# A change to a kernel

A Trainium2 kernel in raw Bass. Each change is traced through the code before it is run; then its result is given, and at the end why.

## The inputs

From the reference program:

~~~python
D_MODEL = 1024
BATCH = 1
SEQ = 256
DEPTH = 1
CONV_CH = 512
CONV_WIDTH = 31
N_HEADS = 8
HEAD_DIM = 64
ATTN_W = N_HEADS * HEAD_DIM
MOBA_BLOCK = 256
MOBA_TOPK = 3
Q_CHUNK = 128
N_EXPERTS = 32
TOP_K = 4
D_FF = D_MODEL
SWIGLU_LIMIT = 7.0
SWIGLU_ALPHA = 1.702
MOE_ROWS = 256
N_IN = 2 * CONV_CH + 3 * ATTN_W + 2 * D_MODEL
EPS = 1e-6
kernel_name = "hybrid_conformer_moba_moe_block"
_drawn_inputs = setup_inputs
def setup_inputs(seed: int = 0) -> dict:
    key = jax.random.key(seed)
    ks = jax.random.split(key, 20)
    L, D, C, A, E, F = DEPTH, D_MODEL, CONV_CH, ATTN_W, N_EXPERTS, D_FF
    n = jax.random.normal
    f32 = jnp.float32
    return {
        "x": n(ks[0], (BATCH, SEQ, D), f32),
        "norm1_g": 1.0 + 0.01 * n(ks[1], (L, D), f32),
        "w_in": n(ks[2], (L, D, N_IN), f32) * D ** -0.5,
        "b_gates": 0.01 * n(ks[3], (L, 2 * D), f32),
        "conv_dw": n(ks[4], (L, CONV_WIDTH, C), f32) * CONV_WIDTH ** -0.5,
        "conv_dw_b": 0.01 * n(ks[5], (L, C), f32),
        "conv_ln_g": 1.0 + 0.01 * n(ks[6], (L, C), f32),
        "conv_ln_b": 0.01 * n(ks[7], (L, C), f32),
        "w_conv_out": n(ks[8], (L, C, D), f32) * C ** -0.5,
        "q_norm_g": 1.0 + 0.01 * n(ks[9], (L, HEAD_DIM), f32),
        "k_norm_g": 1.0 + 0.01 * n(ks[10], (L, HEAD_DIM), f32),
        "w_attn_out": n(ks[11], (L, A, D), f32) * A ** -0.5,
        "w_out": n(ks[12], (L, D, D), f32) * D ** -0.5,
        "norm2_g": 1.0 + 0.01 * n(ks[13], (L, D), f32),
        "w_router": n(ks[14], (L, D, E), f32) * D ** -0.5,
        "b_router": 0.01 * n(ks[15], (L, E), f32),
        "w_up_gate": n(ks[16], (L, E, D, 2 * F), f32) * D ** -0.5,
        "b_up_gate": 0.01 * n(ks[17], (L, E, 2 * F), f32),
        "w_down": n(ks[18], (L, E, F, D), f32) * F ** -0.5,
        "b_down": 0.01 * n(ks[19], (L, E, D), f32),
    }
def setup_inputs(seed=0):
    import zlib
    import numpy as np
    out = dict(_drawn_inputs(seed))
    spreads = {}
    factors = {'norm1_g': 2.987,
     'b_gates': 8.0,
     'conv_dw_b': 8.72,
     'conv_ln_g': 68.217,
     'conv_ln_b': 76.35,
     'q_norm_g': 22.674,
     'k_norm_g': 8.0,
     'b_router': 10.332,
     'b_up_gate': 25.768,
     'b_down': 95.153,
     'norm2_g': 12.052}
    for name, (base, spread) in spreads.items():
        noise = np.random.default_rng([zlib.crc32(name.encode()), seed]).standard_normal(out[name].shape)
        drawn = base * np.exp(spread * noise) if base else spread * noise
        out[name] = __import__('jax').numpy.asarray(drawn.astype(out[name].dtype))
    for name, factor in factors.items():
        out[name] = (out[name] * factor).astype(out[name].dtype)
    return out
~~~

## The kernel

This version passes the check below. Parts that the changes do not touch are left out, as marked.

~~~python
import concourse.bass as bass
from concourse import mybir
from contextlib import ExitStack
F32 = mybir.dt.float32
F32R = mybir.dt.float32r
I32 = mybir.dt.int32
U32 = mybir.dt.uint32
ALU = mybir.AluOpType
ACT = mybir.ActivationFunctionType
AX = mybir.AxisListType
P = 128
T = 256
MT = T // P
D = 1024
KD = D // P
CC = 512
KC = CC // P
TAPS = 31
HEADS = 8
HD = 64
E = 32
TOPK = 4
FF = 1024
LIMIT = 7.0
ALPHA = 1.702
EPS = 1e-6
SLOTS = 32
REP = P // SLOTS
WIDE = 64
MAX_TILES = T // SLOTS
ITEMS = TOPK * T // SLOTS + E
T_FIRST, T_EXPERT, T_TILE, T_ORDER = 0, E + 1, E + 1 + ITEMS, E + 1 + 2 * ITEMS
TABLE = T_ORDER + E
WIDE_FIRST, WIDE_EVERY = 7, 4
GROUPS = 9
UPS = 2
DOWNS = 1
DOWNK = KD // DOWNS
UPK = KD // UPS
FAR = 1e30
def hybrid_block(nc, x, norm1_g, w_in, b_gates, conv_dw, conv_dw_b, conv_ln_g, conv_ln_b, w_conv_out,
# ... lines 42 to 44 left out
    with ctx:
        def sb(name, shape, dt=F32):
            return ctx.enter_context(nc.sbuf_tensor(name, shape, dt))
        def sem(name):
            return ctx.enter_context(nc.semaphore(name))
        def sb_placed(name, columns):
            t = sb(name, [P, columns])
            return t, nc.sbuf_base - 4 * columns
        UP_EVEN, EVEN_AT = sb_placed("up_even", KD * 2 * FF)
        UP_ODD, ODD_AT = sb_placed("up_odd", KD * 2 * FF)
        DOWN_EVEN, DOWN_AT = sb_placed("down_even", KD * D)
        DOWN_ODD, ODD_DOWN_AT = sb_placed("down_odd", KD * D)
        up = [r[:, :].rearrange("p (k n) -> p k n", k=KD) for r in (UP_EVEN, UP_ODD)]
        down = [r[:, :].rearrange("p (k n) -> p k n", k=KD) for r in (DOWN_EVEN, DOWN_ODD)]
        REG_U, REG_E = DOWN_ODD[:, 0:2048], DOWN_ODD[:, 4096:8192]
        E_AT = ODD_DOWN_AT + 4 * 4096
        REG_H = sb("reg_h", [P, 2048])
        REG_M = sb("reg_m", [P, 1280])
        REG_R = sb("reg_r", [P, 1152])
        slots = [REG_E, DOWN_EVEN[:, 0:4096], DOWN_EVEN[:, 4096:8192]]
        def part(name, at, column, n):
            return nc.alloc_sbuf_tensor_at(name, [P, n], F32R, offset=at + 4 * column)
        w_lo = [part("w_lo0", E_AT, 0, 4096), part("w_lo1", DOWN_AT, 0, 4096), part("w_lo2", DOWN_AT, 4096, 4096)]
        w_hi = [part("w_hi0", EVEN_AT, 0, 4096), part("w_hi1", EVEN_AT, 4096, 4096)]
        u_r = [part(n, EVEN_AT, 8192 + 2048 * i, 2048)[:, :].rearrange("p (k t) -> p k t", k=KD)
               for i, n in enumerate(("u_hi", "u_lo"))]
# ... lines 71 to 74 left out
        def tmp(at, n, **kw):
            v = UP_ODD[:, at:at + n]
            return v.rearrange("p (a b) -> p a b", **kw) if kw else v
# ... lines 78 to 98 left out
        def features(m):
            return hx[:, m, :].rearrange("t (f k) -> t k f", k=KD)
# ... lines 101 to 108 left out
        ACT_A, ACT_B, ACT_C = [REG_M[:, 256 * i:256 * i + 256] for i in range(3)]
        actT = REG_R[:, 896:1152].rearrange("p (r s) -> p r s", r=KD)
        XT = REG_R[:, 0:KD * SLOTS].rearrange("p (k s) -> p k s", k=KD)
# ... lines 112 to 145 left out
        turn = REG_M[0:E, 561:561 + 1]
        before = REG_M[0:E, 562:562 + E]
        at_turn = REG_M[0:E, 594:594 + E + 1]
        exp_col = REG_M[0:E, 630:630 + 3]
# ... lines 150 to 163 left out
        bank = [ctx.enter_context(nc.psum_tensor(f"bank{i}", [P, 512], F32)) for i in range(8)]
        UP, ROWS, GA, YB = bank[0:4]
        def up_columns(a, k, q):
            return up[a][:, k, :].rearrange("p (g f) -> p g f", g=2)[:, :, 256 * q:256 * q + 256]
        S_BANKS, T_BANK, O_BANK = bank[4:6], bank[6], bank[7]
        PAR_BANK, RSTD_BANK = bank[4:6]
        acc = bank[4:8]
        def sems(names):
            return [sem(n) for n in names.split()]
        par_in, g1_in, small_in, bup_in, bdown_in, out_sem = sems("par_in g1_in small_in bup_in bdown_in out_sem")
        x_in = [sem(f"x_in{m}") for m in range(MT)]
# ... lines 175 to 182 left out
        ssx, rstd_ready, rstd_row, par_full, par_ready = sems("ssx rstd_ready rstd_row par_full par_ready")
        w_hi_ready, w_lo_ready, u_hi_ready, u_lo_ready = sems("w_hi_ready w_lo_ready u_hi_ready u_lo_ready")
        mix_hi, mix_lo, cv_hi, cv_lo, o_hi = sems("mix_hi mix_lo cv_hi cv_lo o_hi")
        q_copied, qk_std, rqk_ready, qk_scaled, qkT_full, qkT_ready = sems("q_copied qk_std rqk_ready qk_scaled qkT_full qkT_ready")
# ... lines 187 to 194 left out
        up_done = [sem(f"up_done{c}") for c in range(UPS)]
        down_done = [sem(f"down_done{c}") for c in range(DOWNS)]
        clip_ready, lin_ready, sigm_ready, act_ready, actT_ready = sems("clip_ready lin_ready sigm_ready act_ready actT_ready")
        y_high, y_ready, moe_step = sems("y_high y_ready moe_step")
        out_first, out_second = sems("out_first out_second")
        block = ctx.enter_context(nc.Block())
        win = w_in.rearrange("(p k) n -> p k n", k=KD)
        stream = [(win[:, :, 512 * i:512 * i + 512], slots[i % 3].rearrange("p (k n) -> p k n", k=KD))
                  for i in range(GROUPS)]
        ATT_W, CONV_W, OUT_W = GROUPS, GROUPS + 1, GROUPS + 2
        stream.append((w_attn_out.rearrange("(k p) n -> p k n", p=P),
                       slots[ATT_W % 3].rearrange("p (k n) -> p k n", k=KC)))
        stream.append((w_conv_out.rearrange("(k p) n -> p k n", p=P),
                       slots[CONV_W % 3].rearrange("p (k n) -> p k n", k=KC)))
        wout = w_out.rearrange("(k p) n -> p k n", p=P)
        for half in range(2):
            stream.append((wout[:, :, 512 * half:512 * half + 512],
                           slots[(OUT_W + half) % 3].rearrange("p (k n) -> p k n", k=KD)))
        def w_parts(i):
            k = stream[i][1].shape[1]
            return [t[:, :].rearrange("p (k n) -> p k n", k=k) for t in (w_hi[i % 2], w_lo[i % 3])]
        def half_cols(w, b):
            n = w.shape[2] // 2
            return w[:, :, b * n:(b + 1) * n]
        def arrived(eng, i):
            eng.wait_ge(slot_in[i % 3], 16 * (i // 3 + (1 if i % 3 else 0)))
        U_XT = 0
        U_G = U_XT + 4
        def group_use(i, b):
            b += 2 * i
            return U_G + b + (b > 15) + (b > 16)
        U_MEAN, U_VAR = U_G + 16, U_G + 18
        U_ATT = U_G + 2 * GROUPS + 2
        U_CONV = U_ATT + 4
        U_OUT = U_CONV + 4
        U_U2T = U_OUT + 4
        U_LOG = U_U2T + 4
        U_TAB = U_LOG + 1
        U_WIDE = U_TAB + 2
        U_GT = U_TAB + 3
        U_KEYS = U_TAB + 4
        U_TURN = U_TAB + 6
        U_ENDS = U_TAB + 8
        U_ITEMS = U_TAB + 10
        SCORES = 2
        EXPS = SCORES + 1
        LAST_USE = [group_use(i, 1) for i in range(GROUPS)] + [U_ATT + 3, U_CONV + 3, U_OUT + 1, U_OUT + 3]
        def full(eng, u):
            eng.wait_ge(bank_full[u % 4], u // 4 + 1)
        def freed(eng, u):
            eng.wait_ge(bank_free[u % 4], u // 4 + 1)
        def used(eng, i):
            full(eng, LAST_USE[i])
        @block.sync
        def _(sp):
            for m in range(MT):
                sp.dma_start(hx[:, m, :], x[m * P:(m + 1) * P, :]).then_inc(x_in[m], 16)
            def up_part(a, c, n):
                return (UP_EVEN, UP_ODD)[a][:, n * c:n * c + n]
            def down_part(a, c, n):
                return (DOWN_EVEN, DOWN_ODD)[a][:, n * c:n * c + n]
            def load_up(a, c, e):
                n = 4 * FF
                sp.dma_start(up_part(a, c, n), w_up_gate[e, :, :].rearrange("(p k) n -> p (k n)", k=KD)[:, n * c:n * c + n]
                             ).then_inc(up_in[a][c // 2], 16)
            def load_down(a, c, e):
                n = 2 * D
                sp.dma_start(down_part(a, c, n), w_down[e, :, :].rearrange("(p r) n -> p (r n)", r=KD)[:, n * c:n * c + n]
                             ).then_inc(down_in[a][0], 16)
            for i, (src, dst) in enumerate(stream):
                if i >= 3:
                    used(sp, i - 3)
                if i == 0:
# ... lines 268 to 271 left out
                    for r, src in ((28, q_norm_g), (29, k_norm_g)):
                        sp.dma_start(rows[r:r + 1, :].rearrange("r (h d) -> r h d", h=2),
                                     src.rearrange("(r h d) -> r h d", r=1, h=1).to_broadcast([1, 2, HD])).then_inc(par_in, 16)
                else:
                    sp.dma_start(dst, src).then_inc(slot_in[i % 3], 16)
                if i == 5:
# ... lines 278 to 292 left out
            load_up(1, 0, 1)
            used(sp, OUT_W)
            load_up(0, 1, 0)
            load_down(0, 2, 0)
            load_down(0, 3, 0)
            used(sp, OUT_W + 1)
            load_up(0, 0, 0)
            load_up(0, 2, 0)
# ... lines 301 to 305 left out
            def expert_of(t):
                return sp.value_load(cum[0:1, bass.ds(t + T_ORDER, 1)], min_val=0, max_val=E - 1)
            def items_before(t):
                return sp.value_load(cum[0:1, bass.ds(t + T_FIRST, 1)], min_val=1, max_val=ITEMS - 1)
            def fetch_up(a, e, items):
                n = UPK * 2 * FF
                for c in range(UPS):
                    sp.wait_ge(up_done[c], items)
                    sp.dma_start(up_part(a, c, n), w_up_gate[bass.ds(e, 1), :, :].rearrange("e (p k) n -> p (e k n)", k=KD)[:, n * c:n * c + n]
                                 ).then_inc(up_in[a][c], 16)
            def fetch_down(a, e, items):
                n = DOWNK * D
                for c in range(DOWNS):
                    sp.wait_ge(down_done[c], items)
                    sp.dma_start(down_part(a, c, n), w_down[bass.ds(e, 1), :, :].rearrange("e (p r) n -> p (e r n)", r=KD)[:, n * c:n * c + n]
                                 ).then_inc(down_in[a][c], 16)
# ... lines 322 to 334 left out
        def _(pool):
# ... lines 336 to 358 left out
            pool.wait_ge(expert_const, 2)
            nc.gpsimd.tensor_scalar(later[:], exp_col[:, 1:2], 2.0, None, ALU.is_ge).then_inc(expert_const, 1)
            nc.gpsimd.memset(steps_over[:], 1.0).then_inc(expert_const, 1)
            nc.gpsimd.memset(quarter_of[:], 0.0).then_inc(pool_step, 1)
# ... lines 363 to 370 left out
        def _(act):
            steps = [0]
            def step(ins):
                steps[0] += 1
                ins.then_inc(act_step, 1)
                act.wait_ge(act_step, steps[0])
            act.dma_start(g1c[:], norm1_g.rearrange("(p k) -> p k", k=KD)).then_inc(g1_in, 16)
            for r, src, n in ((16, conv_dw_b, 4), (20, conv_ln_g, 4), (24, conv_ln_b, 4)):
                act.dma_start(rows[r:r + n, :], src.rearrange("(r c) -> r c", c=P)).then_inc(par_in, 16)
            act.dma_start(g2c[:], norm2_g.rearrange("(p k) -> p k", k=KD)).then_inc(par_in, 16)
            act.wait_ge(pool_const, 1)
            step(nc.scalar.activation(st[:, 2:3], epst[:], ACT.Sqrt))
            for m in range(MT):
                act.wait_ge(x_in[m], 16)
                step(nc.scalar.activation(junk, hx[:, m, :], ACT.Square, accum_out=st[:, m:m + 1]))
            nc.scalar.activation(st[:, 2:4], st[:, 0:2], ACT.Sqrt, bias=epst[:], scale=1.0 / D).then_inc(ssx, 1)
            act.dma_start(brt[:], b_router.partition_broadcast(P)).then_inc(small_in, 16)
            act.dma_start(wr[:], w_router.rearrange("(p k) n -> p k n", k=KD)).then_inc(small_in, 16)
            for b in range(4):
                freed(act, U_XT + b)
            nc.scalar.activation(u_r[0], uT, ACT.Identity).then_inc(u_hi_ready, 1)
            def weights_high(i, b):
                if i == 0:
                    for c in range(4):
                        act.wait_ge(g0_in[c], 16)
                else:
                    arrived(act, i)
                nc.scalar.activation(half_cols(w_parts(i)[0], b), half_cols(stream[i][1], b), ACT.Identity).then_inc(w_hi_ready, 1)
            weights_high(0, 1)
            for b in range(2):
                weights_high(1, b)
            for b in range(2):
                u = U_G + b
                full(act, u)
                nc.scalar.activation(aT[:, 2 * b:2 * b + 2, :], bank[u % 4][:].rearrange("p (a b) -> p a b", a=2),
                                     ACT.Identity).then_inc(bank_free[u % 4], 1)
                weights_high(2, b)
            for b in range(2):
                u = U_G + 2 + b
                full(act, u)
                nc.scalar.activation(sq[:, 2 * b:2 * b + 2, :], bank[u % 4][:].rearrange("p (a b) -> p a b", a=2),
                                     ACT.Sigmoid).then_inc(bank_free[u % 4], 1)
                weights_high(3, b)
            for i, t in enumerate((qn, kn)):
                for m in range(MT):
                    u = U_G + 4 + 2 * i + m
                    full(act, u)
                    nc.scalar.activation(t[:, m, :], bank[u % 4][:], ACT.Identity).then_inc(q_copied, 1)
                    for h in range(HEADS):
                        c = i * 16 + m * 8 + h
                        o = m * 512 + h * HD
                        ins = nc.scalar.activation(junk[:, o:o + HD], bank[u % 4][:, h * HD:(h + 1) * HD],
                                                   ACT.Square, accum_out=ssqk[:, c:c + 1])
                    ins.then_inc(bank_free[u % 4], 1)
                    freed(act, u)
                    weights_high(4 + i, m)
            nc.scalar.activation(rqk[:], ssqk[:], ACT.Sqrt, bias=epst[:], scale=1.0 / HD).then_inc(qk_std, 1)
            for m in range(MT):
                u = U_G + 8 + m
                full(act, u)
                nc.scalar.activation(vv[:, m, :], bank[u % 4][:], ACT.Identity).then_inc(bank_free[u % 4], 1)
                weights_high(6, m)
            def gate_bank(b, func):
                u = group_use(5, b)
                full(act, u)
                for c in range(2):
                    k = 2 * b + c
                    ins = nc.scalar.activation(gates[:, k, :], bank[u % 4][:, c * T:(c + 1) * T], func, bias=bgc[:, k:k + 1])
                ins.then_inc(bank_free[u % 4], 1)
            for i in range(16):
                if i % 2 == 1 and i < 13:
                    gate_bank((i - 1) // 2, ACT.Identity)
                if i in (2, 4, 6, 8):
                    b = i // 2 - 1
                    weights_high(7 + b // 2, b % 2)
                if i == 12:
                    for b in range(2):
                        weights_high(ATT_W, b)
                h = i - EXPS
                if 0 <= h < HEADS:
                    act.wait_ge(nmx_ready, h + 1)
                    s = sc[h % 3]
                    nc.scalar.activation(s[:, 0:P], s[:, 0:P], ACT.Exp, bias=nmx[:, h % 2, 0:1], scale=HD ** -0.5,
# ... lines 454 to 457 left out
                if 0 <= h < HEADS:
                    act.wait_ge(rsm_ready, h + 1)
                    s = sc[h % 3]
                    nc.scalar.activation(s[:, 0:P], s[:, 0:P], ACT.Identity, scale=rsm[:, h % 2, 0:1]).then_inc(p_scaled, 1)
                    nc.scalar.activation(s[:, P:3 * P], s[:, P:3 * P], ACT.Identity, scale=rsm[:, h % 2, 1:2]).then_inc(p_scaled, 1)
                h = i - EXPS - 2
                if 0 <= h < HEADS:
# ... lines 465 to 467 left out
                    nc.scalar.activation(pT[h % 2], T_BANK[:, 0:384].rearrange("p (a b) -> p a b", a=3),
                                         ACT.Identity).then_inc(t_read, 1)
                c, odd = divmod(i - EXPS - 4, 2)
                if 0 <= c < KC and not odd:
                    act.wait_ge(pv_done, 2 * c + 2)
                    nc.scalar.activation(ao_r[0][:, c, :], O_BANK[:, 0:T], ACT.Identity).then_inc(o_hi, 1)
            for b in range(6):
                freed(act, group_use(5, b))
# ... lines 476 to 479 left out
            gate_bank(7, ACT.Sigmoid)
            weights_high(CONV_W, 0)
            act.wait_ge(z_ready, 1)
            nc.scalar.activation(sq, xc, ACT.Sigmoid).then_inc(sig_ready, 1)
            weights_high(CONV_W, 1)
            act.wait_ge(cT_ready, 1)
            nc.scalar.activation(cv_r[0], cv, ACT.Identity).then_inc(cv_hi, 1)
            full(act, U_ATT + 3)
            for b in range(2):
                weights_high(OUT_W, b)
            for b in range(4):
                act.wait_ge(mix_ready, b + 1)
                if b == 0:
                    full(act, LAST_USE[GROUPS - 1])
                nc.scalar.activation(u_r[0][:, 2 * b:2 * b + 2, :], mixT[:, 2 * b:2 * b + 2, :], ACT.Identity).then_inc(mix_hi, 1)
            full(act, U_CONV + 3)
            for b in range(2):
                weights_high(OUT_W + 1, b)
            step(nc.scalar.activation(st[:, 14:15], epst[:], ACT.Sqrt))
            for m in range(MT):
                freed(act, U_OUT + m)
                step(nc.scalar.activation(junk2[:, 0:512], hx[:, m, 0:512], ACT.Square, accum_out=st[:, 22 + m:23 + m]))
            step(nc.scalar.activation(st[:, 20:22], st[:, 22:24], ACT.Identity, bias=epst[:], scale=1.0 / D))
            for m in range(MT):
                freed(act, U_OUT + 2 + m)
# ... lines 505 to 516 left out
            with act.Fori(0, items) as n:
# ... lines 518 to 522 left out
                for half in range(2):
                    r = slice(half * 64, half * 64 + 64)
                    nc.scalar.activation(ys[0:64, half, :], YB[r, :], ACT.Identity, scale=gslot[r, :]).then_inc(y_high, 1)
            for half, done in enumerate((scattered_left, scattered)):
                act.wait_ge(done, items + 1)
                nc.scalar.activation(outs[:, 0, 512 * half:512 * half + 512], acc[half][:], ACT.Identity).then_inc(out_first, 1)
        @block.vector
        def _(dve):
            steps = [0]
            def done(ins):
                steps[0] += 1
                ins.then_inc(dve_step, 1)
                return steps[0]
            def step(ins):
                dve.wait_ge(dve_step, done(ins))
            nc.vector.memset(ys[:].bitcast(F32), 0.0).then_inc(y_ready, 2)
            nc.vector.memset(hotT[:].bitcast(F32), 0.0).then_inc(hotT_ready, 1)
            dve.wait_ge(ssx, 1)
            nc.vector.reciprocal(st[:, 4:6], st[:, 2:4]).then_inc(rstd_ready, 1)
            dve.wait_ge(g1_in, 16)
            dve.wait_ge(rstd_row, 1)
            step(nc.vector.tensor_copy(rstd_c, RSTD_BANK[:, 0:T]))
            for b in range(4):
                u = U_XT + b
                full(dve, u)
                for k in (2 * b, 2 * b + 1):
                    ins = nc.vector.scalar_tensor_tensor(uT[:, k, :], bank[u % 4][:, k % 2 * T:(k % 2 + 1) * T], g1c[:, k:k + 1],
                                                         rstd_c, ALU.mult, ALU.mult)
                ins.then_inc(bank_free[u % 4], 1)
            for b in range(4):
                freed(dve, U_XT + b)
            dve.wait_ge(u_hi_ready, 1)
            nc.vector.tensor_tensor(u_r[1], uT, u_r[0].bitcast(F32), ALU.subtract).then_inc(u_lo_ready, 1)
            def weights_low(i, b):
                hi, lo = w_parts(i)
                dve.wait_ge(w_hi_ready, 2 * i + b)
                nc.vector.tensor_tensor(half_cols(lo, b), half_cols(stream[i][1], b), half_cols(hi, b).bitcast(F32),
                                        ALU.subtract).then_inc(w_lo_ready, 1)
            weights_low(0, 1)
            for b in range(2):
                weights_low(1, b)
            dve.wait_ge(par_full, 1)
            nc.vector.tensor_copy(par[:], PAR_BANK[:, 0:30]).then_inc(par_ready, 1)
            nc.vector.tensor_copy(dwT[:], PAR_BANK[:, 64:64 + KC * TAPS].rearrange("p (c w) -> p c w", c=KC)).then_inc(par_ready, 1)
            for b in range(2):
                weights_low(2, b)
            dve.wait_ge(par_ready, 2)
            dve.wait_ge(pool_const, 6)
            for b in range(2):
                for u in (U_G + b, U_G + 2 + b):
                    freed(dve, u)
                nc.vector.tensor_tensor(hp[:, 2 * b:2 * b + 2, TAPS - 1:], aT[:, 2 * b:2 * b + 2, :],
                                        sq[:, 2 * b:2 * b + 2, :], ALU.mult).then_inc(a_ready, 1)
                weights_low(3, b)
            dve.wait_ge(a_ready, 2)
            landed = [0] * KC
            def taps(first, end):
                for w in range(first, end):
                    for c in range(KC):
                        tap = hp[:, c, w:w + T]
                        if w == 0:
                            landed[c] = done(nc.vector.tensor_scalar(cv[:, c, :], tap, dwT[:, c, 0:1], dwb[:, c:c + 1], ALU.mult, ALU.add))
                        else:
                            dve.wait_ge(dve_step, landed[c])
                            ins = nc.vector.scalar_tensor_tensor(cv[:, c, :], tap, dwT[:, c, w:w + 1], cv[:, c, :], ALU.mult, ALU.add)
                            if w == TAPS - 1 and c == KC - 1:
                                ins.then_inc(cv_done, 1)
                            else:
                                landed[c] = done(ins)
            early_taps = 13
# ... lines 593 to 611 left out
            for j in range(4):
                i, m = divmod(j, 2)
                dve.wait_ge(qkT_full, j + 1)
                nc.vector.tensor_scalar((qT, kT)[i][:, :, m * P:(m + 1) * P], bank[4 + j][:].rearrange("p (a b) -> p a b", a=4),
                                        (qg, kg)[i], None, ALU.mult).then_inc(qkT_ready, 1)
            taps(12, early_taps)
            def attention_low(c):
                dve.wait_ge(o_hi, c + 1)
                nc.vector.tensor_tensor(ao_r[1][:, c, :], O_BANK[:, 0:T], ao_r[0][:, c, :].bitcast(F32), ALU.subtract).then_inc(o_read, 1)
            for h in range(HEADS + 1):
                if h < HEADS:
# ... lines 623 to 631 left out
                    step(nc.vector.reduce_max(mx[:, h % 2, 1:2], s[:, P:3 * P], AX.X))
                    nc.vector.tensor_scalar(nmx[:, h % 2, :], mx[:, h % 2, :], -HD ** -0.5, None, ALU.mult).then_inc(nmx_ready, 1)
                if h >= 1:
                    g = h - 1
# ... lines 636 to 641 left out
                if h in (2, 3, 5, 7):
                    b = (2, 3, 5, 7).index(h)
                    weights_low(7 + b // 2, b % 2)
                if h >= 4 and h % 2 == 0:
                    attention_low((h - 4) // 2)
            full(dve, U_MEAN)
# ... lines 648 to 677 left out
            def mix_low(b):
                dve.wait_ge(mix_hi, b + 1)
                m = slice(2 * b, 2 * b + 2)
                nc.vector.tensor_tensor(u_r[1][:, m, :], mixT[:, m, :], u_r[0][:, m, :].bitcast(F32), ALU.subtract).then_inc(mix_lo, 1)
            for b in range(4):
                u = U_CONV + b
# ... lines 684 to 696 left out
            def add_to_h(n, m):
                u = U_OUT + 2 * n + m
                full(dve, u)
                hs = hx[:, m, n * 512:(n + 1) * 512]
                nc.vector.tensor_tensor(hs, hs, bank[u % 4][:], ALU.add).then_inc(bank_free[u % 4], 1)
# ... lines 702 to 715 left out
            def build_hot(slot, e):
                for m in range(MT):
                    nc.vector.tensor_scalar(hot[:, m, :], slot, pos[:, m, e], st[:, 6 + m:7 + m], ALU.is_equal, ALU.mult).then_inc(hot_built, 1)
            def build_rest(slot, e):
                for m in range(MT):
                    nc.vector.tensor_scalar(hotg[:, m, :].rearrange("p (r s) -> p r s", r=REP),
                                            slot.unsqueeze(1).to_broadcast([P, REP, SLOTS]),
                                            pos[:, m, e], None, ALU.is_equal).then_inc(rest_built, 1)
                    nc.vector.tensor_scalar(gcur[:, m:m + 1], gate[:, m, e], 1.0, None, ALU.mult).then_inc(rest_built, 1)
            def build_sel(e):
                nc.vector.tensor_scalar(sel[:], quarter_of[:], pick[:, e], None, ALU.mult).then_inc(sel_ready, 1)
            dve.wait_ge(pool_const, 14)
            build_sel(slice(0, 1))
# ... lines 729 to 737 left out
            dve.wait_ge(dve_step, last)
            nc.vector.tensor_scalar(st[:, 16:18], top[:, :, 0], -1.0, None, ALU.mult).then_inc(v0_ready, 1)
            for m in range(MT):
                last = done(nc.vector.max_index(topi[:, m, :], top[:, m, :], lg[:, m, :]))
# ... lines 742 to 757 left out
            step(nc.vector.scalar_tensor_tensor(pos[:], tb[:, 0:2 * E].rearrange("p (m e) -> p m e", m=MT), 1.0, msk[:],
                                                ALU.add, ALU.mult))
            step(nc.vector.tensor_scalar(pos[:], pos[:], -1.0, None, ALU.add))
            dve.wait_ge(dve_step, eqg_done)
            build_hot(iota[:, 0:SLOTS], slice(0, 1))
            slot_starts = iota[0:E, 0:T].rearrange("e (k s) -> e k s", s=SLOTS)[:, 1:MAX_TILES, 0]
            nc.vector.tensor_scalar(steps_over[:, 1:MAX_TILES], slot_starts, cn, None, ALU.is_lt).then_inc(bank_free[U_TAB % 4], 1)
            freed(dve, U_TAB)
            step(nc.vector.tensor_reduce(exp_col[:, 0:1], steps_over[:], AX.X, ALU.add))
# ... lines 767 to 774 left out
            def rows_to_xt(n, rows):
                dve.wait_ge(gathered, n + 1)
                nc.vector.transpose(XT, rows[:, 0:256].rearrange("p (f k) -> p k f", k=KD)).then_inc(rows_turned, 1)
                dve.wait_ge(rows_turned, n + 1)
                nc.vector.tensor_tensor(XT, XT, g2c[:].unsqueeze(2).to_broadcast([P, KD, SLOTS]), ALU.mult).then_inc(xt_ready, 1)
            full(dve, U_KEYS)
            step(nc.vector.tensor_scalar(before[:], bank[U_KEYS % 4][0:E, 0:E], key[:, 3:4], None, ALU.is_lt))
            step(nc.vector.tensor_reduce(turn[:], before[:], AX.X, ALU.add))
            nc.vector.tensor_scalar(at_turn[:], iota[0:E, 0:E + 1], turn[:], None, ALU.is_equal).then_inc(bank_free[U_KEYS % 4], 1)
            full(dve, U_GT)
            nc.vector.tensor_copy(gT[:], bank[U_GT % 4][0:2 * E, 0:T]).then_inc(bank_free[U_GT % 4], 1)
# ... lines 786 to 788 left out
            full(dve, U_ENDS)
            nc.vector.tensor_scalar(past, iota[0:E, 0:ITEMS], bank[U_ENDS % 4][0:E, 0:1], None, ALU.is_ge).then_inc(bank_free[U_ENDS % 4], 1)
            full(dve, U_ITEMS)
            ib = bank[U_ITEMS % 4]
# ... lines 793 to 795 left out
            step(nc.vector.tensor_tensor(trow, iota[0:1, 0:ITEMS], ib[0:1, 128:128 + ITEMS], ALU.subtract))
            nc.vector.tensor_scalar(cum[0:1, T_TILE:T_TILE + ITEMS], trow, MAX_TILES - 1.0, None, ALU.min).then_inc(cum_ready, 1)
            def expert_of(n):
                return dve.value_load(cum[0:1, bass.ds(n + T_EXPERT, 1)], min_val=0, max_val=E - 1)
            def slot_of(n):
                j = dve.value_load(cum[0:1, bass.ds(n + T_TILE, 1)], min_val=0, max_val=MAX_TILES - 1)
                return iota[:, bass.ds(j * SLOTS, SLOTS)]
            dve.wait_ge(cum_ready, 1)
            items = dve.value_load(cum[0:1, E:E + 1], min_val=1, max_val=ITEMS - 1)
            with dve.Fori(0, items) as n:
# ... lines 806 to 810 left out
                dve.wait_ge(up_done[UPS - 1], n + 1)
                nc.vector.tensor_scalar(ACT_A, UP[:, 0:256], LIMIT, None, ALU.min).then_inc(clip_ready, 1)
                nc.vector.tensor_scalar(ACT_C, UP[:, 256:512], LIMIT, -LIMIT, ALU.min, ALU.max).then_inc(lin_ready, 1)
                dve.wait_ge(lin_ready, n + 1)
# ... lines 815 to 835 left out
        def _(pe):
            mm = nc.tensor.matmul
            def claim(u):
                if u >= 4:
                    freed(pe, u - 4)
            def product(o, lhs, rhs, n):
                for k in range(n):
                    ins = mm(o, lhs(k), rhs(k), start=(k == 0), stop=(k == n - 1))
                return ins
            pe.wait_ge(pool_const, 1)
            for m in range(MT):
                pe.wait_ge(x_in[m], 16)
                for b in range(4):
                    for k in (2 * b, 2 * b + 1):
                        c = k % 2 * T + m * P
                        ins = nc.tensor.transpose(bank[(U_XT + b) % 4][:, c:c + P], features(m)[:, k, :], ident[:])
                    if m == MT - 1:
                        ins.then_inc(bank_full[(U_XT + b) % 4], 1)
            pe.wait_ge(rstd_ready, 1)
            for m in range(MT):
                ins = mm(RSTD_BANK[:, m * P:(m + 1) * P], st[:, 4 + m:5 + m].to_broadcast([P, P]), ident[:], start=True, stop=True)
            ins.then_inc(rstd_row, 1)
            def product3(o, lhs, rhs, n, before=None):
                for k in range(n):
                    if before:
                        before(k)
                    for i, (a, b) in enumerate(((0, 0), (0, 1), (1, 0))):
                        ins = mm(o, lhs(a, k), rhs(b, k), start=(k == 0 and i == 0), stop=(k == n - 1 and i == 2))
                return ins
            def split(i, b):
                pe.wait_ge(w_lo_ready, 2 * i + b)
            def channel_group_bank(i, b, after=None):
                split(i, b)
                w = w_parts(i)
                u = group_use(i, b)
                claim(u)
                for c in range(2):
                    ch = 2 * b + c
                    ins = product3(bank[u % 4][:, c * T:(c + 1) * T], lambda a, k: w[a][:, k, ch * P:(ch + 1) * P],
                                   lambda a, k: u_r[a][:, k, :], KD)
                    if c == 1:
                        ins.then_inc(bank_full[u % 4], 1)
                    elif after:
                        after()
            claim(U_G)
            for c in range(2):
                for k in range(KD):
                    if c == 0 and k % 2 == 0:
                        freed(pe, U_XT + k // 2)
                        pe.wait_ge(g0_in[k // 2], 16)
                    ins = mm(bank[U_G % 4][:, c * T:(c + 1) * T], stream[0][1][:, k, c * P:(c + 1) * P], uT[:, k, :],
                             start=(k == 0), stop=(k == KD - 1))
            ins.then_inc(bank_full[U_G % 4], 1)
            pe.wait_ge(par_in, 16 * 8)
            nc.tensor.transpose(PAR_BANK[:, 0:30], rows, ident[0:30, 0:30])
            for c in range(KC):
                ins = nc.tensor.transpose(PAR_BANK[:, 64 + c * TAPS:64 + (c + 1) * TAPS], dwr[:, c * P:(c + 1) * P], ident[0:TAPS, 0:TAPS])
            ins.then_inc(par_full, 1)
            pe.wait_ge(u_lo_ready, 1)
            channel_group_bank(0, 1)
            for b in range(2):
                channel_group_bank(1, b)
            def token_group(i, base, before=None):
                w = w_parts(i)
                for b in range(2):
                    split(i, b)
                    for m in range(MT):
                        u = base + m
                        if b == 0:
                            claim(u)
                        ins = product3(bank[u % 4][:, b * T:(b + 1) * T], lambda a, k: u_r[a][:, k, m * P:(m + 1) * P],
                                       lambda a, k: w[a][:, k, b * T:(b + 1) * T], KD, before if b == 0 and m == 0 else None)
                        if b == 1:
                            ins.then_inc(bank_full[u % 4], 1)
            for i in range(2, 5):
                token_group(i, U_G + 2 * i)
            def head(h):
                q0 = (h % 2) * HD
                return slice(q0, q0 + HD), h // 2
            def scores(h):
                r, c = head(h)
                if h < 2:
                    pe.wait_ge(qkT_ready, 4)
                else:
                    pe.wait_ge(s_read, h - 1)
                s = S_BANKS[h % 2]
                mm(s[:, 0:P], qT[r, c, 0:P], kT[r, c, 0:P], start=True, stop=True)
                mm(s[:, P:3 * P], qT[r, c, P:T], kT[r, c, :], start=True, stop=True).then_inc(s_full, 1)
            def transposed_probs(h):
                pe.wait_ge(p_scaled, 2 * h + 2)
                if h >= 1:
                    pe.wait_ge(t_read, h)
                for j in range(3):
                    ins = nc.tensor.transpose(T_BANK[:, j * P:(j + 1) * P], sc[h % 3][:, j * P:(j + 1) * P], ident[:])
                ins.then_inc(t_full, 1)
            def attend(h):
                r, c = head(h)
                pe.wait_ge(t_read, h + 1)
                if h % 2 == 0 and h >= 2:
                    pe.wait_ge(o_read, h // 2)
                p = pT[h % 2]
                v = [vv[:, m, h * HD:(h + 1) * HD] for m in range(MT)]
                mm(O_BANK[r, 0:P], v[0], p[:, 0, :], start=True, stop=True)
                mm(O_BANK[r, P:T], v[0], p[:, 1, :], start=True, stop=False)
                mm(O_BANK[r, P:T], v[1], p[:, 2, :], start=False, stop=True).then_inc(pv_done, 1)
            def qk_transposes():
                pe.wait_ge(qk_scaled, 2)
                for j in range(4):
                    i, m = divmod(j, 2)
                    for c in range(KC):
                        ins = nc.tensor.transpose(bank[4 + j][:, c * P:(c + 1) * P], (qn, kn)[i][:, m, c * P:(c + 1) * P], ident[:])
                    ins.then_inc(qkT_full, 1)
            def between(i):
# ... lines 949 to 954 left out
                if i == 11:
                    pe.wait_ge(cv_done, 1)
                    claim(U_MEAN)
                    product(bank[U_MEAN % 4][:, 0:T], lambda k: ones[:], lambda k: cv[:, k, :], KC).then_inc(bank_full[U_MEAN % 4], 1)
                if i == 13:
                    pe.wait_ge(sqr_ready, 1)
                    claim(U_VAR)
                    product(bank[U_VAR % 4][:, 0:T], lambda k: ones[:], lambda k: sq[:, k, :], KC).then_inc(bank_full[U_VAR % 4], 1)
                if 0 <= i - SCORES - 4 < HEADS:
                    if i == SCORES + 4:
# ... lines 965 to 967 left out
            for i in range(5, GROUPS):
                for b in range(2):
                    slot = 4 * (i - 5) + 2 * b
                    channel_group_bank(i, b, lambda: between(slot))
                    between(slot + 1)
            def branch(i, base, src, b):
                if b % 2 == 0:
                    split(i, b // 2)
                w = w_parts(i)
                u = base + b
                claim(u)
                for c in range(2):
                    ch = 2 * b + c
                    ins = product3(bank[u % 4][:, c * T:(c + 1) * T], lambda a, k: w[a][:, k, ch * P:(ch + 1) * P],
                                   lambda a, k: src[a][:, k, :], KC)
                ins.then_inc(bank_full[u % 4], 1)
            pe.wait_ge(o_read, KC)
            for b in range(4):
                branch(ATT_W, U_ATT, ao_r, b)
            pe.wait_ge(cv_lo, 1)
            for b in range(4):
                branch(CONV_W, U_CONV, cv_r, b)
            token_group(OUT_W, U_OUT, lambda k: pe.wait_ge(mix_lo, k // 2 + 1))
            def transpose_h(m):
                freed(pe, U_OUT + m)
                freed(pe, U_OUT + 2 + m)
                for b in range(2):
                    u = U_U2T + 2 * m + b
                    claim(u)
                    for j in range(4):
                        k = 4 * b + j
                        ins = nc.tensor.transpose(bank[u % 4][:, j * P:(j + 1) * P], features(m)[:, k, :], ident[:])
                    ins.then_inc(bank_full[u % 4], 1)
            def logits(m):
                for b in range(2):
                    freed(pe, U_U2T + 2 * m + b)
                return product(bank[U_LOG % 4][:, m * E:(m + 1) * E], lambda k: u2T[:, k, m * P:(m + 1) * P], lambda k: wr[:, k, :], KD)
            w = w_parts(OUT_W + 1)
            for b in range(2):
                split(OUT_W + 1, b)
            for m in range(MT):
                u = U_OUT + 2 + m
                claim(u)
                for b in range(2):
                    ins = product3(bank[u % 4][:, b * T:(b + 1) * T], lambda a, k: u_r[a][:, k, m * P:(m + 1) * P],
                                   lambda a, k: w[a][:, k, b * T:(b + 1) * T], KD)
                    if b == 1:
                        ins.then_inc(bank_full[u % 4], 1)
                    elif m == 1:
                        transpose_h(0)
            pe.wait_ge(small_in, 32)
            claim(U_LOG)
            logits(0)
            transpose_h(1)
            def seed(j):
                return mm(acc[j][:], ident[:], hx[:, j // 2, j % 2 * 512:(j % 2 + 1) * 512], start=True, stop=False, skip_group_check=True)
            seed(0)
            logits(1).then_inc(bank_full[U_LOG % 4], 1)
            seed(1)
            seed(2)
            seed(3)
            def gather(o):
                for m in range(MT):
                    for q in range(REP):
                        ins = mm(o[q * SLOTS:(q + 1) * SLOTS, 0:256], hot[:, m, :], hx[:, m, 256 * q:256 * q + 256],
                                 start=(m == 0), stop=(m == MT - 1))
                ins.then_inc(gathered, 1)
# ... lines 1035 to 1062 left out
            def bias(n):
                pe.wait_ge(sel_ready, n + 1)
                mm(UP[:], sel[:], bup[:], start=True, stop=False, skip_group_check=True)
# ... lines 1066 to 1080 left out
            def scatter(n):
                for half, done in enumerate((scattered_left, scattered)):
                    pe.wait_ge(y_ready, 2 * n + 1 + half)
                    for m in range(MT):
                        ins = mm(acc[2 * m + half][:], hotT[:, m, :], ys[:, half, :], start=False, stop=False, skip_group_check=True)
                    ins.then_inc(done, 1)
# ... lines 1087 to 1117 left out
            def tiles_of(e, a, pair):
                first = pe.value_load(cum[0:1, bass.ds(e, 1)], min_val=0, max_val=ITEMS - 1)
                end = pe.value_load(cum[0:1, bass.ds(e + 1, 1)], min_val=1, max_val=ITEMS - 1)
                with pe.Fori(first, end) as n:
                    tile(n, a, pair)
            end = pe.alloc_register("first_end")
            with pe.Fori(0, end) as n:
                tile(n, 0, 0)
                pe.wait_ge(cum_ready, 1)
# ... lines 1127 to 1139 left out
_INS = ["x", "norm1_g", "w_in", "b_gates", "conv_dw", "conv_dw_b", "conv_ln_g", "conv_ln_b", "w_conv_out",
        "q_norm_g", "k_norm_g", "w_attn_out", "w_out", "norm2_g", "w_router", "b_router",
        "w_up_gate", "b_up_gate", "w_down", "b_down"]
def kernel(**inputs):
# ... lines 1144 to 1148 left out
    for name in _INS:
# ... lines 1150 to 1152 left out
        args.append(nc.dram_tensor("in_" + name, a.shape, mybir.dt.from_np(a.dtype), kind="ExternalInput").ap())
    result = nc.dram_tensor("out_0", (T, D), F32, kind="ExternalOutput").ap()
# ... lines 1155 to 1158 left out
~~~

## The check

Each version is built for the chip and then run in the instruction-level simulator with its race detector on. The run must end, and the outputs must be finite and agree with the reference within bounds. A version can fail by a data race, a semaphore race, a deadlock, NaN or inf, wrong values, a read of memory that it has not written, or a refusal by the build. The simulator fills memory that was never written with NaN and refuses most reads of bytes that still belong to an earlier tile. The race detector takes semaphore waits and drains, with what follows from them, as order. Queue order serves between TensorE's matmuls and transposes, except in the row-tile case below; on another engine it does not order a compute instruction's write after an earlier compute instruction's read, whatever the distance. It also counts as data races, when nothing orders them, two engines on one PSUM bank and 32-partition quadrant, reads included; two matmuls from different row tiles of one tiling mode into one bank and quadrant; and two Pool instructions in which different Q7 cores both read or both write the same 16 partitions, the cores being counted from each operand's start partition. A wait on an engine's compute instruction covers its earlier compute instructions. Most reads of SBUF or PSUM bytes last written under another tensor's name are refused, padding included.

## Change 1, to the kernel above

~~~diff
--- before.py
+++ after.py
@@ -213,7 +213,10 @@
         def w_parts(i):
             k = stream[i][1].shape[1]
             return [t[:, :].rearrange("p (k n) -> p k n", k=k) for t in (w_hi[i % 2], w_lo[i % 3])]
-        def half_cols(w, b):
+        BY_TOKENS = (2, 3, 4, OUT_W, OUT_W + 1)
+        def half_of(i, w, b):
+            if i in BY_TOKENS:
+                return w[:, b * KD // 2:(b + 1) * KD // 2, :]
             n = w.shape[2] // 2
             return w[:, :, b * n:(b + 1) * n]
         def arrived(eng, i):
@@ -395,7 +398,7 @@
                         act.wait_ge(g0_in[c], 16)
                 else:
                     arrived(act, i)
-                nc.scalar.activation(half_cols(w_parts(i)[0], b), half_cols(stream[i][1], b), ACT.Identity).then_inc(w_hi_ready, 1)
+                nc.scalar.activation(half_of(i, w_parts(i)[0], b), half_of(i, stream[i][1], b), ACT.Identity).then_inc(w_hi_ready, 1)
             weights_high(0, 1)
             for b in range(2):
                 weights_high(1, b)
@@ -556,7 +559,7 @@
             def weights_low(i, b):
                 hi, lo = w_parts(i)
                 dve.wait_ge(w_hi_ready, 2 * i + b)
-                nc.vector.tensor_tensor(half_cols(lo, b), half_cols(stream[i][1], b), half_cols(hi, b).bitcast(F32),
+                nc.vector.tensor_tensor(half_of(i, lo, b), half_of(i, stream[i][1], b), half_of(i, hi, b).bitcast(F32),
                                         ALU.subtract).then_inc(w_lo_ready, 1)
             weights_low(0, 1)
             for b in range(2):
@@ -855,8 +858,8 @@
             for m in range(MT):
                 ins = mm(RSTD_BANK[:, m * P:(m + 1) * P], st[:, 4 + m:5 + m].to_broadcast([P, P]), ident[:], start=True, stop=True)
             ins.then_inc(rstd_row, 1)
-            def product3(o, lhs, rhs, n, before=None):
-                for k in range(n):
+            def product3(o, lhs, rhs, n, first=0, end=None, before=None):
+                for k in range(first, end or n):
                     if before:
                         before(k)
                     for i, (a, b) in enumerate(((0, 0), (0, 1), (1, 0))):
@@ -895,16 +898,18 @@
             channel_group_bank(0, 1)
             for b in range(2):
                 channel_group_bank(1, b)
+            def token_product(i, u, m, b, before=None):
+                w = w_parts(i)
+                return product3(bank[u % 4][:], lambda a, k: u_r[a][:, k, m * P:(m + 1) * P], lambda a, k: w[a][:, k, :], KD,
+                                KD // 2 * b, KD // 2 * (b + 1), before)
             def token_group(i, base, before=None):
-                w = w_parts(i)
                 for b in range(2):
                     split(i, b)
                     for m in range(MT):
                         u = base + m
                         if b == 0:
                             claim(u)
-                        ins = product3(bank[u % 4][:, b * T:(b + 1) * T], lambda a, k: u_r[a][:, k, m * P:(m + 1) * P],
-                                       lambda a, k: w[a][:, k, b * T:(b + 1) * T], KD, before if b == 0 and m == 0 else None)
+                        ins = token_product(i, u, m, b, before if m == 0 else None)
                         if b == 1:
                             ins.then_inc(bank_full[u % 4], 1)
             for i in range(2, 5):
@@ -1002,15 +1007,13 @@
                 for b in range(2):
                     freed(pe, U_U2T + 2 * m + b)
                 return product(bank[U_LOG % 4][:, m * E:(m + 1) * E], lambda k: u2T[:, k, m * P:(m + 1) * P], lambda k: wr[:, k, :], KD)
-            w = w_parts(OUT_W + 1)
             for b in range(2):
                 split(OUT_W + 1, b)
             for m in range(MT):
                 u = U_OUT + 2 + m
                 claim(u)
                 for b in range(2):
-                    ins = product3(bank[u % 4][:, b * T:(b + 1) * T], lambda a, k: u_r[a][:, k, m * P:(m + 1) * P],
-                                   lambda a, k: w[a][:, k, b * T:(b + 1) * T], KD)
+                    ins = token_product(OUT_W + 1, u, m, b)
                     if b == 1:
                         ins.then_inc(bank_full[u % 4], 1)
                     elif m == 1:
~~~

### Trace

1. The hunks in order.
 - `half_of(i, w, b)` replaces `half_cols`. For groups in `BY_TOKENS` = (2, 3, 4, 11, 12) (`OUT_W = GROUPS + 2 = 11`) it slices dim 1 (k); for the others it slices columns.
 - `weights_high`: the ScalarE read of the stream slot and the write of `w_hi[i % 2]` use the new slice.
 - `weights_low`: the VectorE operands use the same slice.
 - `product3` gains `first=0, end=None` ahead of `before`, and its k range is `range(first, end or n)`.
 - `token_product` is new: N = 512 output over the whole bank, k half b. `token_group` calls it, with `before` passed for m == 0 in both halves.
 - The OUT_W + 1 loop loses `w = w_parts(OUT_W + 1)` and calls `token_product`.

2. Slice arithmetic. `w[:, b * KD // 2:(b + 1) * KD // 2, :]` has KD = 8. For b = 0 it is `0*8//2 = 0` to `8//2 = 4`; for b = 1 it is `8//2 = 4` to `16//2 = 8`. The two halves cover k 0..7. In `token_product`, `KD // 2 * b` and `KD // 2 * (b + 1)` give 0..4 and 4..8. They match.

3. Shapes. Streams 2, 3, 4 come from `win` with `k=KD`, hence [128, 8, 512]. Streams 11, 12 come from `wout`, 1024 rows over p = 128, so also k = 8, and 512 columns. `w_parts(i)` views 4096 columns as k = 8, n = 512. A half is [128, 4, 512], 2048 contiguous elements. All three operands of `weights_low` have that shape. ATT_W = 9 and CONV_W = 10 have k = KC = 4 and 1024 columns; they are not in `BY_TOKENS` and keep the column slice that `branch` consumes with `split(i, b // 2)`.

4. Are groups in `BY_TOKENS` exactly those consumed by token products? `for i in range(2, 5): token_group(i, ...)` covers 2, 3, 4; `token_group(OUT_W, ...)` covers 11; the last loop covers 12. Groups 0, 1 and 5..8 go through `channel_group_bank`, which waits `split(i, b)` and reads columns `ch*P` with ch = 2b + c, that is 256b to 256b+256, the column half. Closed by those lines.

5. Does each token matmul read only what its wait covers? `split(i, b)` waits `w_lo_ready >= 2i + b`. Group 0 gives one increment (`weights_low(0, 1)`), group 1 two, so after low(i, b) the count is 2i + b: low(1,0) gives 2, low(1,1) gives 3, low(2,0) gives 4. For i = 2, b = 0 the wait is 4, k is 0..3, and both hi and lo of k 0..3 are written, hi because `weights_low` waits `w_hi_ready >= 2*i + b`. For b = 1 the wait is 5, k 4..7. Closed.

6. Matmul legality. The output is `bank[u % 4][:]`, [128, 512] fp32, 2 KiB, one bank; the Trainium skill's PSUM page allows up to 512 columns per matmul within one bank. The moving operand is `w[a][:, k, :]`, 512 columns of float32r; the tensor engine page gives 128×512 for all dtypes. The stationary operand is `u_r[a][:, k, 128m:128m+128]`, [128, 128] F32R, as before. `seed(j)` in the printed code also writes a 512-wide bank. The one float32r to float32r pairing is unchanged.

7. Accumulation flags. For b = 0: k 0..3, start at (0, 0), no stop. For b = 1: k 4..7, no start, stop at k = 7, i = 2. So each bank gets one start and one stop over 24 matmuls.

8. Is a group left open across other work harmful? In `token_group` the order is m0 b0, m1 b0, m0 b1, m1 b1, with u = base and base + 1. For i = 2, base = U_G + 4 = 8: banks 0 and 1, distinct. Does another start hit an open bank between? Nothing else is issued between inside the group. For OUT_W, base = U_OUT. Numbers: U_G = 4, U_ATT = 4 + 18 + 2 = 24, U_CONV = 28, U_OUT = 32, U_U2T = 36, U_LOG = 40. U_OUT, U_OUT+1 are banks 0 and 1. Closed.

9. The last loop, where `elif m == 1: transpose_h(0)` runs between the halves. u = 34 (bank 2) for m = 0, 35 (bank 3) for m = 1. At m = 1, after b = 0, bank 3 holds an open group. `transpose_h(0)` does `freed(pe, U_OUT)`, `freed(pe, U_OUT + 2)`, then claims u = 36 and 37, banks 0 and 1: transposes there clear bits in banks 0 and 1 only, never bank 3. Could it deadlock? `freed(U_OUT + 2)` = use 34, filled by m = 0 at b == 1, already issued; `add_to_h` frees it on `full(dve, 34)`. Use 35 is not awaited. `claim(36)` awaits use 32, `claim(37)` use 33, freed by `add_to_h(0, m)`, whose full increments came from `token_group(OUT_W)`. Closed, within the printed lines; the order of calls to `add_to_h` is left out but unchanged.

10. Does VectorE or ScalarE touch a bank while half done? `bank_full` is still incremented only at b == 1, and readers wait `full`. The claim at b == 0 waits the bank's previous use. Closed.

11. The `before` argument. `token_group(OUT_W, U_OUT, lambda k: pe.wait_ge(mix_lo, k // 2 + 1))` with m == 0: b = 0 waits for k 0..3 → mix_lo 1, 2; b = 1 waits k 4..7 → 3, 4. m = 1, b = 0 reads `u_r` k 0..3, after those waits on the same queue. m = 1, b = 1 follows m = 0, b = 1. All covered. `token_product` passes `before` as the sixth positional, after n, first, end: `product3(o, lhs, rhs, n, first, end, before)`. Right position. Other callers pass four arguments; `end or n` gives n.

12. Could waiting between halves deadlock? Earlier, m = 0 b = 0 waited for all of mix_lo 1..4; now less is needed early. But `split(11, 1)` (w_lo_ready >= 23) is now met before mix_lo 3 and 4 are awaited. Formerly both were also needed before the b = 1 products; the signals need nothing from PE's new interior order: `weights_high(11)` waits `full(U_ATT + 3)`, `mix_hi` waits `mix_ready` and `LAST_USE[8]`. Nothing waits on an OUT_W product before bank_full. Closed.

13. Reuse of buffers. `w_hi[i % 2]` half b of group 4 is rewritten over group 2. Formerly a column half of group i overwrote the same half of i - 2; now group 2's k-half 0 overwrites group 0's full column range for k 0..3, and group 5's column half overlaps both k-halves of group 3. What orders ScalarE writes after PE reads? For i = 2, b = 0: `full(act, U_G + 0)` precedes `weights_high(2, 0)`. Use U_G is group 0's first bank, read from `stream[0][1]` and `uT`, not w_hi[0]. Group 0's half 1 (columns 256..511 of w_hi[0]) is read by `channel_group_bank(0, 1)`, which signals use U_G + 1 = 5. That is awaited only at b = 1, after `weights_high(2, 0)`.

14. Previously `weights_high(2, 0)` wrote columns 0..255, which group 0 never read from w_hi. Now it writes k 0..3, all columns of w_hi[0], including columns 256..511 which `channel_group_bank(0, 1)` reads. Does another wait order it? `arrived(act, 2)` waits `slot_in[2] >= 16`, the stream 2 load, i < 3, with no `used`. `full(act, U_G)` fires at the end of the group 0 first bank, before `pe.wait_ge(u_lo_ready, 1)` and `channel_group_bank(0, 1)` on PE. A preceding ACT wait is `arrived(act, 1)`. No printed wait covers use 5. So the write races the read of w_hi[0].

15. Others. `weights_high(3, 0)` after `full(U_G + 2)` = use 6, group 1 bank 0; group 1 bank 1 is use 7, same fault on w_hi[1]. For w_lo, `weights_low(3, 0)` overwrites w_lo[0] k 0..3 after `freed` of uses 4 and 6, which follows group 0 bank 1 on PE, so ordered. `weights_high(5, 0)` over group 3 comes after `full(U_G + 8)` = 12, and group 3's uses 10 and 11; PE order covers it.

16. Forecast: ScalarE's `weights_high(2, 0)` write of w_hi[0] k 0..3 is unordered with TensorE's reads in `channel_group_bank(0, 1)`. The detector works on order, so the race is reported on every schedule; wrong values would only follow from it. Flags, shapes and waits elsewhere close.

Verdict before the run: it fails with a data race (chance of passing: 4 in 100).

### Result

The version failed with a data race.

~~~text
RaceCondition: Single-core race (core 0)
WRITE(w_hi0_52) without proper synchronization with prior op READ(w_hi0_52) which is DVE instruction #14, but this WRITE is only synchronized with DVE instructions through #12.
Prior Instruction I-624 : DVE TensorTensor wait:S[w_hi_ready]>=1 out=[dt.float32r@w_lo0_49_set+256:[[4096, 128], [512, 8], [1, 256]]] in=[dt.float32@down_odd_set+4352:[[8192, 128], [512, 8], [1, 256]], dt.float32@w_hi0_52_set+256:[[4096, 128], [512, 8], [1, 256]]] op=AluOpType.subtract  update:S[w_lo_ready]++1
Current Instruction I-313 : ACT Activation wait:S[slot_in2]>=16 out=[dt.float32r@w_hi0_52_set:[[4096, 128], [1, 2048]]] in=[dt.float32@down_even_set+4096:[[8192, 128], [1, 2048]], 0, 1, 0] func=ActivationFunctionType.Identity  update:S[w_hi_ready]++1
~~~

## Trying a fix

The current instruction is `weights_high(2, 0)`: it waits for slot_in2 and writes columns 0 to 2047 of w_hi0, k 0..3. The prior I-624, DVE instruction #14, is `weights_low(0, 1)`, reading columns 256..511 of all eight k. Step 14 found this write but named the TensorE reader. `full(act, U_G)` signals a product without w_hi0; only use 5 follows the subtraction. The row slice in `half_of` made the two halves overlap. A repair has to wait for the previous owner's last use wherever the slicing changes. Groups 2 and 3 need uses 5 and 7. Going back to columns, groups 5 and 6 need uses 11 and 13: `full(act, u)` there covers only 10 and 12, while m = 1, b = 1 still reads every column. Step 15 took use 12 for group 5.

~~~diff
--- before.py
+++ after.py
@@ -408,4 +408,5 @@
                 nc.scalar.activation(aT[:, 2 * b:2 * b + 2, :], bank[u % 4][:].rearrange("p (a b) -> p a b", a=2),
                                      ACT.Identity).then_inc(bank_free[u % 4], 1)
+                full(act, U_G + 1)
                 weights_high(2, b)
             for b in range(2):
@@ -414,4 +415,5 @@
                 nc.scalar.activation(sq[:, 2 * b:2 * b + 2, :], bank[u % 4][:].rearrange("p (a b) -> p a b", a=2),
                                      ACT.Sigmoid).then_inc(bank_free[u % 4], 1)
+                full(act, U_G + 3)
                 weights_high(3, b)
             for i, t in enumerate((qn, kn)):
@@ -427,4 +429,5 @@
                     ins.then_inc(bank_free[u % 4], 1)
                     freed(act, u)
+                    full(act, U_G + 5 + 2 * i)
                     weights_high(4 + i, m)
             nc.scalar.activation(rqk[:], ssqk[:], ACT.Sqrt, bias=epst[:], scale=1.0 / HD).then_inc(qk_std, 1)
@@ -433,4 +436,5 @@
                 full(act, u)
                 nc.scalar.activation(vv[:, m, :], bank[u % 4][:], ACT.Identity).then_inc(bank_free[u % 4], 1)
+                full(act, U_G + 9)
                 weights_high(6, m)
             def gate_bank(b, func):
~~~

Uses 5, 7, 9, 11 and 13 end the products of groups 0 to 4, and the product of each of these uses waited for its `w_lo_ready`, so both TensorE and VectorE reads come before the overwrite. The new risk is a deadlock: none of these uses needs the high part held back behind it, and their banks were freed earlier. The repeated waits count increments already ordered before later ones. The left-out VectorE lines around `weights_low(4, b)` likely keep that order and remain the main doubt. Chance of passing: 89 in 100.

The patched version passed the check.

The pass shows the added waits complete without deadlock; the patched version was not run on a chip. It cures the race, but `full(act, U_G + 5 + 2 * i)` over-orders at i = 0 for the first half (m = 0), where the `full` of use 8 already there sufficed. Overlap of first-half copies with second-half products is given up. "only use 5 follows the subtraction" is false: uses 6 and 7 follow too. No run tested the group 5 and 6 waits alone. The forecast guessed at left-out VectorE lines.

## Why change 1 failed

The rule is from the check: a write after another engine's read needs an order made by waits or drains. Before the change, group 2's first half was columns 0..255, which group 0 never reads from `w_hi`, and the second half waited for use `U_G + 1`. From group 3 to group 8 each half overwrote the same column half of the group two before it.

A chip is exposed too (not run): the Trainium skill's architecture page says engines run independently and synchronise only through semaphores.

The trace in hindsight. The forecast was right. Steps 13 and 14 decided it. They named PE's reads where the message names DVE's; the PE pair is likely unordered too, by the same missing wait.

Step 15 is false where it says "`weights_high(5, 0)` over group 3 comes after `full(U_G + 8)` = 12": that write waited for use 10. Step 13's "Formerly a column half of group i overwrote the same half of i - 2" holds only up to group 8: `ATT_W` has k = 4 and 1024 columns, so its column half covers other bytes than group 7's. Group 6 over group 4 was missed, so step 16's claim that waits elsewhere close is false too. Step 11 calls `before` the sixth positional argument; in `product3(o, lhs, rhs, n, first, end, before)` it is the seventh, and it is passed in the right place.

The patched version's pass settles the doubts in steps 9 and 12, which leaned on left-out lines.

To carry over. When a buffer's halves are re-cut along another axis, recheck every overwrite between old-cut and new-cut groups: each new half overlaps both old halves, so its wait must cover the last reader of both, on every engine that reads them.
